# A change to a kernel

A Trainium2 kernel in Tile. Each change is traced through the code before it is run; then its result is given, and at the end why.

## The inputs

From the reference program:

~~~python
D_MODEL = 2048
BATCH = 1
SEQ = 256
DEPTH = 1
A_HEADS = 8
A_HEAD_DIM = 128
A_WIDTH = A_HEADS * A_HEAD_DIM
MOBA_BLOCK = 256
MOBA_TOPK = 3
MOBA_Q_CHUNK = 16
REL_BUCKETS = 32
REL_MAX_EXACT = 16
REL_MAX_DIST = 128
B_HEADS = 8
B_KEY_DIM = 128
B_VAL_DIM = 128
B_FWIDTH = B_HEADS * B_KEY_DIM
B_IWIDTH = B_HEADS * B_VAL_DIM
HGRN_CHUNK = 64
D_FF = ((8 * D_MODEL // 3 + 255) // 256) * 256
PLE_DIM = 256
NORM_EPS = 1e-6
IN_SIZES = (A_WIDTH, A_WIDTH, A_WIDTH, B_FWIDTH, B_FWIDTH, B_IWIDTH, B_IWIDTH, D_MODEL, D_MODEL)
IN_WIDTH = sum(IN_SIZES)
kernel_name = "hybrid_moba_hgrn2_gated_block"
_first_inputs = setup_inputs
_narrow_inputs = setup_inputs
_drawn_inputs = setup_inputs
def setup_inputs(seed: int = 0) -> dict:
    key = jax.random.key(seed)
    ks = jax.random.split(key, 16)
    def w(k, shape, fan_in):
        return jax.random.normal(k, shape, jnp.float32) * fan_in ** -0.5
    def gain(k, shape):
        return 1.0 + 0.01 * jax.random.normal(k, shape, jnp.float32)
    return {
        "x": jax.random.normal(ks[0], (BATCH, SEQ, D_MODEL), jnp.float32),
        "p": jax.random.normal(ks[1], (DEPTH, BATCH, SEQ, PLE_DIM), jnp.float32),
        "norm_mix": gain(ks[2], (DEPTH, D_MODEL)),
        "w_in": w(ks[3], (DEPTH, D_MODEL, IN_WIDTH), D_MODEL),
        "hgrn_norm": gain(ks[4], (DEPTH, B_IWIDTH)),
        "w_proj_a": w(ks[5], (DEPTH, A_WIDTH, D_MODEL), A_WIDTH),
        "w_proj_b": w(ks[6], (DEPTH, B_IWIDTH, D_MODEL), B_IWIDTH),
        "w_out": w(ks[7], (DEPTH, D_MODEL, D_MODEL), D_MODEL),
        "norm_ffn": gain(ks[8], (DEPTH, D_MODEL)),
        "w_gate_up": w(ks[9], (DEPTH, D_MODEL, 2 * D_FF), D_MODEL),
        "w_down": w(ks[10], (DEPTH, D_FF, D_MODEL), D_FF),
        "w_ple": w(ks[11], (DEPTH, PLE_DIM, D_MODEL), PLE_DIM),
        "w_ple_gate": w(ks[12], (DEPTH, D_MODEL, D_MODEL), D_MODEL),
        "rel_bias": 0.1 * jax.random.normal(ks[13], (REL_BUCKETS, A_HEADS), jnp.float32),
        "hgrn_lb_logits": 0.1 * jax.random.normal(ks[14], (DEPTH + 1, B_FWIDTH), jnp.float32),
        "norm_final": gain(ks[15], (D_MODEL,)),
    }
def setup_inputs(seed=0):
    import zlib
    import numpy as np
    out = dict(_first_inputs(seed))
    spreads = {}
    factors = {}
    for name, (base, spread) in spreads.items():
        noise = np.random.default_rng([zlib.crc32(name.encode()), seed]).standard_normal(out[name].shape)
        drawn = base * np.exp(spread * noise) if base else spread * noise
        out[name] = __import__('jax').numpy.asarray(drawn.astype(out[name].dtype))
    for name, factor in factors.items():
        out[name] = (out[name] * factor).astype(out[name].dtype)
    return out
def setup_inputs(seed=0):
    out = dict(_narrow_inputs(seed))
    wider = {'norm_mix': 8.38,
     'hgrn_norm': 12.0,
     'norm_ffn': 9.83,
     'rel_bias': 7.03,
     'norm_final': 6.19}
    for name, times in wider.items():
        mean = out[name].mean()
        out[name] = (mean + times * (out[name] - mean)).astype(out[name].dtype)
    return out
def setup_inputs(seed=0):
    import zlib
    import numpy as np
    out = dict(_drawn_inputs(seed))
    spreads = {}
    factors = {}
    for name, (base, spread) in spreads.items():
        noise = np.random.default_rng([zlib.crc32(name.encode()), seed]).standard_normal(out[name].shape)
        drawn = base * np.exp(spread * noise) if base else spread * noise
        out[name] = __import__('jax').numpy.asarray(drawn.astype(out[name].dtype))
    for name, factor in factors.items():
        out[name] = (out[name] * factor).astype(out[name].dtype)
    return out
~~~

## The kernel

This version passes the check below. Parts that the changes do not touch are left out, as marked.

~~~python
import math
from collections import deque
from contextlib import ExitStack
import numpy as np
import concourse.bass as bass
import concourse.tile as tile
from concourse import mybir
from concourse._compat import with_exitstack
from concourse.masks import make_identity
F32 = mybir.dt.float32
F32R = mybir.dt.float32r
AF = mybir.ActivationFunctionType
OP = mybir.AluOpType
AX = mybir.AxisListType
P = 128
D = 2048
# ... lines 17 to 24 left out
def bucket_onehot():
    n = np.arange(SEQ)[::-1]
    large = EXACT + np.floor(np.log(np.maximum(n, EXACT) / EXACT) / math.log(MAX_DIST / EXACT)
                             * (NBUCKET - EXACT) + 1e-9).astype(np.int64)
    b = np.where(n < EXACT, n, np.minimum(large, NBUCKET - 1))
    return (np.arange(NBUCKET)[:, None] == b[None, :]).astype(np.float32)
@with_exitstack
def hybrid_block_kernel(ctx: ExitStack, tc: tile.TileContext, x, p, norm_mix, w_in, hgrn_norm, w_proj_a,
# ... lines 33 to 39 stand in the diff
    wpool = ctx.enter_context(tc.tile_pool(name="wpool", bufs=1))
    dram = ctx.enter_context(tc.tile_pool(name="dram", bufs=1, space=bass.MemoryType.DRAM))
    pg = ctx.enter_context(tc.tile_pool(name="pg", bufs=4, space=bass.MemoryType.PSUM))
    pt = ctx.enter_context(tc.tile_pool(name="pt", bufs=2, space=bass.MemoryType.PSUM))
    pa = ctx.enter_context(tc.tile_pool(name="pa", bufs=2, space=bass.MemoryType.PSUM))
    ctx.enter_context(tc.manual_schedule())
    def region(i, shape, dtype=F32):
        return regs.tile(shape, dtype, tag=f"r{i}", name=f"r{i}")
# ... lines 48 to 52 left out
        return w.rearrange("a k n -> (a k) n") if len(w.shape) == 3 else w
    w_in, w_proj_a, w_proj_b, w_out, w_gate_up, w_down, w_ple, w_ple_gate = map(
        flat, (w_in, w_proj_a, w_proj_b, w_out, w_gate_up, w_down, w_ple, w_ple_gate))
    xd = x.rearrange("b (h p) d -> p (b h) d", p=P)
    pd = p.rearrange("a b (h p) d -> p (a b h) d", p=P)
    od = out.rearrange("b (h p) d -> p (b h) d", p=P)
    def rows(v):
        if len(v.shape) == 1:
# ... lines 61 to 68 stand in the diff
    def load_w(i):
        b, c = chunks[i]
        t = wpool.tile([P, 2, 512], F32, tag="raw", name="raw", bufs=RAW)
        b["raw"][c] = t
# ... lines 73 to 85 stand in the diff
            return
        b, c = chunks[i]
        for kt in (2 * c, 2 * c + 1):
# ... lines 89 to 125 stand in the diff
        return [stage(s) for s in range(n // 2)]
    def split_x(ps, d, j, g0=None, g1=None):
        if g0 is None:
            nc.scalar.copy(d[:, j:j + 2, 0, :], ps)
            nc.vector.tensor_tensor(out=d[:, j:j + 2, 1, :], in0=ps, in1=d[:, j:j + 2, 0, :].bitcast(F32),
                                    op=OP.subtract)
            return
        for k, g in enumerate((g0, g1)):
            nc.scalar.activation(d[:, j + k, 0, :], ps[:, k, :], AF.Copy, scale=g)
            nc.vector.scalar_tensor_tensor(d[:, j + k, 1, :], ps[:, k, :], g, d[:, j + k, 0, :].bitcast(F32),
                                           op0=OP.mult, op1=OP.subtract)
    def rstd(r, ss, count, n):
        v, t = small(n, "rs_v%d" % n), small(n, "rs_t%d" % n)
        nc.vector.tensor_scalar(v, ss, 1.0 / count, EPS, op0=OP.mult, op1=OP.add)
        nc.scalar.activation(t, v, AF.Sqrt)
        nc.vector.reciprocal(r, t)
        nc.vector.tensor_tensor(out=t, in0=r, in1=r, op=OP.mult)
        nc.vector.tensor_tensor(out=t, in0=t, in1=v, op=OP.mult)
        nc.vector.tensor_scalar(t, t, -0.5, 1.5, op0=OP.mult, op1=OP.add)
        nc.vector.tensor_tensor(out=r, in0=r, in1=t, op=OP.mult)
# ... lines 146 to 164 stand in the diff
    tok = {}
    def dest(key, reg, c):
        def get():
            if key not in tok:
                tok[key] = tok_tile(reg)
# ... lines 170 to 186 stand in the diff
        return (name, lambda kt: (store[kt // 4], kt % 4))
    fh = feats("h", hT)
    names = [("q", 8, 0), ("k", 9, 1024), ("v", 10, 2048), ("qb", 13, 3072), ("ib", 14, 5120),
             ("fb", 11, 4096), ("gb", 12, 6144)]
    for nm, reg, c0 in names:
        for c in range(2):
            d = dest(nm, reg, c)
# ... lines 194 to 202 stand in the diff
            lo_q.popleft()()
    for g, base in ((0, 7168), (1, 9216)):
        for c in range(4):
# ... lines 206 to 215 stand in the diff
    sig = lambda g, c, half: tok["sig", g, c // 2][:, half, (c % 2) * 512:(c % 2) * 512 + 512]
# ... lines 217 to 231 stand in the diff
            tok["x", i] = t = tok_tile(15 + i)
            for half in range(2):
# ... lines 234 to 240 stand in the diff
                hi_q.append(reload_x(c // 2))
        return go
    for c in range(4):
        block(w_proj_a, c * 512, ("ya", lambda kt: (yF[kt // 4], kt % 4)), ev_pa(c))
    for c in range(4):
# ... lines 246 to 259 stand in the diff
                hi_q.append(lambda: norm_r(r2, ss[1]))
        return go
    for c in range(4):
# ... lines 263 to 276 stand in the diff
        block(w_gate_up, j * 512, feats("x2", x2F), ev_g)
        block(w_gate_up, D_FF + j * 512, feats("x2", x2F), ev_u, done)
# ... lines 279 to 285 stand in the diff
                hi_q.append(load_final)
        return go
    def load_p():
        t = regs.tile([P, 2, SEQ], F32, tag="r17", name="p_in")
        nc.gpsimd.dma_start(t, pd)
        hi_q.extend(to_feat("p", 0, lambda k, half: t[:, half, k * P:k * P + P], lambda: pfeat, n=2))
    def load_final():
        tok["gf"] = t = region(8, [P, D])
# ... lines 294 to 320 stand in the diff
        b["nk"] = b["w"].shape[0] // P
        b["raw"], b["hl"] = {}, {}
        chunks.extend((b, c) for c in range(b["nk"] // 2))
    def attention():
        scale = 1.0 / math.sqrt(P)
        S = {}
        def head(h):
            q, k, v = tok["q"], tok["k"], tok["v"]
            hs = slice(h * P, h * P + P)
            def s1():
                ps = pt.tile([P, 2, SEQ], F32, name="tp")
                for i, t in enumerate((q, k)):
                    for half in range(2):
                        nc.tensor.transpose(ps[:, i, half * P:half * P + P], t[:, half, hs], ident)
                S["qk"] = regs.tile([P, 2, SEQ], F32, tag="r17", name="qkT")
                nc.scalar.copy(S["qk"], ps)
            def s2():
                ps = pa.tile([P, 512], F32, name="aux")
# ... lines 339 to 341 left out
                S["s"] = s = regs.tile([P, 384], F32, tag="r18", name="probs")
                m, z = S["mz"][:, 0, :], S["mz"][:, 1, :]
                G = tok["G"][:, h, :]
                cut = (slice(0, 128), slice(128, 384))
                nc.vector.scalar_tensor_tensor(s[:, cut[0]], ps[:, cut[0]], scale, G[:, 128:256],
                                               op0=OP.mult, op1=OP.add)
                nc.vector.scalar_tensor_tensor(s[:, cut[1]], ps[:, cut[1]], scale, G,
                                               op0=OP.mult, op1=OP.add)
# ... lines 350 to 355 left out
                for i in range(2):
                    nc.vector.tensor_scalar(s[:, cut[i]], s[:, cut[i]], z[:, i:i + 1], None, op0=OP.mult)
            def s3():
                ps = pt.tile([P, 2, SEQ], F32, name="tp")
                s = S["s"]
                nc.tensor.transpose(ps[:, 0, 0:P], s[:, 0:128], ident)
                nc.tensor.transpose(ps[:, 0, P:], s[:, 128:256], ident)
                nc.tensor.transpose(ps[:, 1, P:], s[:, 256:384], ident)
                S["pT"] = t = regs.tile([P, 384], F32, tag="r16", name="pT")
                nc.scalar.copy(t[:, 0:256], ps[:, 0, :])
                nc.vector.tensor_copy(t[:, 256:384], ps[:, 1, P:])
            def s4():
                ps = pa.tile([P, 512], F32, name="aux")
# ... lines 369 to 372 left out
                d = lazy(yF, h // 4, 4 + h // 4)()
                nc.scalar.copy(d[:, h % 4, 0, :], ps[:, 0:256])
                nc.vector.tensor_tensor(out=d[:, h % 4, 1, :], in0=ps[:, 0:256],
                                        in1=d[:, h % 4, 0, :].bitcast(F32), op=OP.subtract)
                ready.add(("ya", h))
                if h == HEADS - 1:
                    tok["attn_done"] = True
            return [s1, s2, s3, s4]
        def begin():
            S["mz"] = consts.tile([P, 2, 2], F32, name="mz")
# ... lines 383 to 386 left out
    def hgrn():
        W2 = HEADS * SEQ
        S = {}
# ... lines 390 to 392 left out
        def f_stage(g):
            def go():
                if g == 0:
                    S["F"], S["K"] = big(8), big(10)
                ps = pt.tile([P, 2, SEQ], F32, name="tp")
                for i in range(2):
                    h = 2 * g + i
                    for half in range(2):
                        nc.tensor.transpose(ps[:, i, half * P:half * P + P],
                                            tok["fb"][:, half, h * P:h * P + P], ident)
                for i in range(2):
                    h = 2 * g + i
                    nc.vector.tensor_scalar(S["F"][:, h, :], ps[:, i, :], oml_col(h), lb_col(h),
                                            op0=OP.mult, op1=OP.add)
                hs = slice(2 * g, 2 * g + 2)
                nc.vector.tensor_scalar(S["K"][:, hs, :], S["F"][:, hs, :], -1.0, 1.0,
                                        op0=OP.mult, op1=OP.add)
# ... lines 410 to 412 left out
            def go():
                v = S["F"][:, 4 * g:4 * g + 4, :]
                nc.scalar.activation(v, v, AF.Ln)
            return go
        L += [ln_stage(0), ln_stage(1)]
        def scan_stage(g):
            def go():
                if g == 0:
                    S["m"] = m = region(9, [P, 2 * SEQ])
                    nc.gpsimd.memset(m, 1.0)
                    nc.gpsimd.memset(m.rearrange("p (c t) -> p c t", t=64)[:, :, 0:1], 0.0)
                    S["b"] = big(11)
                hs = slice(2 * g, 2 * g + 2)
                nc.vector.tensor_tensor_scan(fl(S["b"][:, hs, :]), S["m"], fl(S["F"][:, hs, :]), 0.0,
                                             op0=OP.mult, op1=OP.add)
            return go
        L += [scan_stage(g) for g in range(4)]
        def e_stage(g):
            def go():
                if g == 0:
                    S["E"], S["dec"] = big(8), consts.tile([P, HEADS, 4], F32, name="dec")
                hs = slice(4 * g, 4 * g + 4)
                nc.scalar.activation(S["E"][:, hs, :], S["b"][:, hs, :], AF.Exp)
                nc.vector.tensor_copy(S["dec"][:, hs, :],
                                      S["E"][:, hs, :].rearrange("p h (c t) -> p h c t", t=64)[:, :, :, 63])
            return go
        def q_stage(g):
            def go():
                if g == 0:
                    S["q"] = big(9)
                ps = pt.tile([P, 2, SEQ], F32, name="tp")
                for i in range(2):
                    h = 2 * g + i
                    for half in range(2):
                        nc.tensor.transpose(ps[:, i, half * P:half * P + P],
                                            tok["qb"][:, half, h * P:h * P + P], ident)
                hs = slice(2 * g, 2 * g + 2)
                nc.vector.tensor_tensor(out=S["q"][:, hs, :], in0=ps, in1=S["E"][:, hs, :], op=OP.mult)
            return go
        def kd_stage(g):
            def go():
                if g == 0:
                    S["E2"], S["kd"] = big(8), big(13)
                hs = slice(4 * g, 4 * g + 4)
                e = S["E2"][:, hs, :]
                nc.scalar.activation(e, S["b"][:, hs, :], AF.Exp, scale=-1.0)
                nc.vector.tensor_tensor(out=S["kd"][:, hs, :], in0=S["K"][:, hs, :], in1=e, op=OP.mult)
            return go
        def ke_stage(g):
            def go():
                if g == 0:
                    S["E3"] = big(8)
                hs = slice(4 * g, 4 * g + 4)
                e, b, k = S["E3"][:, hs, :], S["b"][:, hs, :], S["K"][:, hs, :]
                c4 = lambda t: t.rearrange("p h (c t) -> p (h c) t", t=64)
                last = c4(b)[:, :, 63:64].to_broadcast([P, 16, 64])
                nc.vector.tensor_tensor(out=c4(e), in0=last, in1=c4(b), op=OP.subtract)
                nc.scalar.activation(e, e, AF.Exp)
                nc.vector.tensor_tensor(out=k, in0=k, in1=e, op=OP.mult)
# ... lines 472 to 474 left out
        def kt_stage(g):
            def go():
                if g == 0:
                    S["ke"] = tok_tile(8)
                half, h0 = divmod(4 * g, 8)
                ps = pt.tile([P, 4, P], F32, name="tp")
                for i in range(4):
                    nc.tensor.transpose(ps[:, i, :], S["K"][:, h0 + i, half * P:half * P + P], ident)
                nc.scalar.copy(S["ke"][:, half, h0 * P:h0 * P + 512], ps.rearrange("p h d -> p (h d)"))
            return go
        L += [kt_stage(g) for g in range(4)]
        def a_stage(h):
            def go():
                if h == 0:
                    S["o"], S["tmp"] = tok_tile(11), region(10, [P, 2, 512])
                    S["aT"] = consts.tile([P, 2, 2, 64], F32, name="aT")
                hs = slice(h * P, h * P + P)
                v = tok["ib"]
                ps = pa.tile([P, 512], F32, name="aux")
                p2 = pt.tile([P, 512], F32, name="tp")
                U = [ps[:, 128:256], p2[:, 0:128], ps[:, 256:384]]
                for c in range(4):
                    half, j = divmod(c, 2)
                    cs = slice(c * 64, c * 64 + 64)
                    rs = slice(j * 64, j * 64 + 64)
                    nc.tensor.matmul(ps[rs, half * 64:half * 64 + 64], lhsT=S["kd"][:, h, cs],
                                     rhs=S["q"][:, h, cs], start=True, stop=True)
                for c in range(3):
                    half, j = divmod(c, 2)
                    rs = slice(j * 64, j * 64 + 64)
                    nc.tensor.matmul(U[c], lhsT=S["ke"][rs, half, hs], rhs=v[rs, half, hs],
                                     start=True, stop=True)
                aT, st = S["aT"][:, h % 2], S["tmp"][:, h % 2]
                nc.vector.tensor_tensor(out=aT, in0=ps[:, 0:128].rearrange("p (c t) -> p c t", t=64),
                                        in1=S["mask"][:, None, :].to_broadcast([P, 2, 64]), op=OP.mult)
                nc.scalar.copy(st[:, 0:P], U[0])
                for c in (1, 2):
                    nc.vector.scalar_tensor_tensor(st[:, c * P:c * P + P], st[:, (c - 1) * P:c * P],
                                                   S["dec"][:, h, c:c + 1], U[c],
                                                   op0=OP.mult, op1=OP.add)
            return go
        def o_stage(h):
            def go():
                hs = slice(h * P, h * P + P)
                v = tok["ib"]
                aT, st = S["aT"][:, h % 2], S["tmp"][:, h % 2]
                ps = pa.tile([P, 512], F32, name="aux")
                for c in range(4):
                    half, j = divmod(c, 2)
                    rs = slice(j * 64, j * 64 + 64)
                    o = ps[rs, half * P:half * P + P]
                    nc.tensor.matmul(o, lhsT=aT[rs, half, :], rhs=v[rs, half, hs], start=True, stop=c == 0)
                    if c:
                        nc.tensor.matmul(o, lhsT=S["q"][:, h, c * 64:c * 64 + 64],
                                         rhs=st[:, (c - 1) * P:c * P], start=False, stop=True)
                nc.scalar.copy(S["o"][:, :, hs], ps[:, 0:256].rearrange("p (a d) -> p a d", a=2))
            return go
        def mask_stage():
            S["mask"] = m = consts.tile([P, 64], F32, name="causal")
# ... lines 534 to 538 left out
        L.append(mask_stage)
        for h in range(HEADS):
            L.append(a_stage(h))
            if h:
                L.append(o_stage(h - 1))
        L.append(o_stage(HEADS - 1))
        def sq_stage(half):
            def go():
                if half == 0:
                    S["sq"] = tok_tile(13)
                    S["ss"] = consts.tile([P, 16], F32, name="hss")
                    S["r"] = consts.tile([P, 16], F32, name="hr")
                nc.scalar.activation(S["sq"][:, half, :], S["o"][:, half, :], AF.Square)
                nc.vector.tensor_reduce(S["ss"][:, 8 * half:8 * half + 8],
                                        S["sq"][:, half, :].rearrange("p (h d) -> p h d", d=P),
                                        axis=AX.X, op=OP.add)
            return go
        def y_stage(g):
            def go():
                for i in range(4):
                    half, h = divmod(4 * g + i, 8)
                    hs = slice(h * P, h * P + P)
                    o = S["o"][:, half, hs]
                    nc.vector.scalar_tensor_tensor(o, o, S["r"][:, 8 * half + h:8 * half + h + 1],
                                                   tok["gb"][:, half, hs], op0=OP.mult, op1=OP.mult)
            return go
        L += [sq_stage(0), sq_stage(1), lambda: rstd(S["r"], S["ss"], P, 16)]
        L += [y_stage(g) for g in range(4)]
        for b in range(2):
# ... lines 568 to 607 stand in the diff
        nc.vector.tensor_tensor(out=m, in0=a, in1=b, op=OP.max)
        nc.vector.tensor_tensor(out=e0, in0=a, in1=m, op=OP.subtract)
        nc.vector.tensor_tensor(out=e1, in0=b, in1=m, op=OP.subtract)
        nc.scalar.activation(lbt[:, 0:2, :], lbt[:, 0:2, :], AF.Exp)
        nc.vector.tensor_tensor(out=m, in0=e0, in1=e1, op=OP.add)
        nc.vector.reciprocal(m, m)
        nc.vector.tensor_tensor(out=e0, in0=e0, in1=m, op=OP.mult)
        nc.vector.tensor_scalar(e1, e0, -1.0, 1.0, op0=OP.mult, op1=OP.add)
    lo_q.append(lb_stage)
    def bias_stage():
        ps = pa.tile([P, 512], F32, name="aux")
        nc.tensor.matmul(ps[0:HEADS, 0:SEQ], lhsT=rb, rhs=oh, start=True, stop=True)
        u = regs.tile([HEADS, 384], F32, tag="r17", name="u")
# ... lines 621 to 625 left out
    def rev_stage():
# ... lines 627 to 630 left out
        T["J"] = j = regs.tile([P, P], F32, tag="r18", name="antidiag")
        nc.gpsimd.memset(j, 0.0)
        nc.gpsimd.affine_select(out=j, in_=j, pattern=[[1, P]], compare_op=OP.not_equal, fill=1.0,
                                base=1 - P, channel_multiplier=1)
        tok["G"] = region(15, [P, HEADS, SEQ])
    def g_stage(i):
        def go():
            ps = pa.tile([P, 512], F32, name="aux")
            hs = slice(2 * i, 2 * i + 2)
            nc.tensor.matmul(ps, lhsT=T["J"], rhs=T["rev"][:, hs, :].rearrange("p h t -> p (h t)"),
# ... lines 641 to 672 stand in the diff
def kernel(**inputs):
    import numpy as _np
    import concourse.bacc as _bacc
    import concourse.tile as _tile
    from concourse import mybir as _mybir
    from concourse.bass_utils import run_bass_kernel_spmd as _run
    nc = _bacc.Bacc("TRN2", target_bir_lowering=False, num_devices=1)
# ... lines 680 to 682 left out
    for name, a in values.items():
        arrays[f"in_{name}_dram"] = a
        args.append(nc.dram_tensor(f"in_{name}_dram", a.shape, _mybir.dt.from_np(a.dtype), kind="ExternalInput").ap())
    for i, (shape, dtype) in enumerate(_OUTS):
        dt = _mybir.dt.from_np(_np.dtype(dtype))
        args.append(nc.dram_tensor(f"out_{i}_dram", shape, dt, kind="ExternalOutput").ap())
# ... lines 689 to 693 left out
~~~

## The check

Each version is built for the chip and then run in the instruction-level simulator with its race detector on. The run must end, and the outputs must be finite and agree with the reference within bounds. A version can fail by a data race, a semaphore race, a deadlock, NaN or inf, wrong values, a read of memory that it has not written, or a refusal by the build. The simulator fills memory that was never written with NaN and refuses most reads of bytes that still belong to an earlier tile. Tile gives a tile its slot at its first write; tiles of one tag take their slots in the order in which the code first writes them, while other ready work may be reordered; a deadlock over slots is found when the kernel is built.

## Change 1, to the kernel above

~~~diff
--- before.py
+++ after.py
@@ -33,7 +33,7 @@
                         w_proj_b, w_out, norm_ffn, w_gate_up, w_down, w_ple, w_ple_gate, rel_bias,
                         lb_logits, norm_final, onehot, out):
     nc = tc.nc
-    RAW, SPL = 5, 3
+    RAW, SPL, WARM = 5, 3, 10
     ahead = SPL - 1
     consts = ctx.enter_context(tc.tile_pool(name="consts", bufs=1))
     regs = ctx.enter_context(tc.tile_pool(name="regs", bufs=1))
@@ -61,8 +61,8 @@
             return v.rearrange("(r c) -> r c", c=P)
         return v.rearrange("a (r c) -> (a r) c", c=P)
     blocks = []
-    def block(w, col, feats, evac, done=None):
-        blocks.append(dict(w=w, col=col, feats=feats, evac=evac, done=done))
+    def block(w, col, feats, evac, done=None, keep=None):
+        blocks.append(dict(w=w, col=col, feats=feats, evac=evac, done=done, keep=keep))
     chunks = []
     hi_q, lo_q = deque(), deque()
     ready = set()
@@ -73,13 +73,20 @@
         w = b["w"]
         nc.sync.dma_start(t, w[c * 256:(c + 1) * 256, b["col"]:b["col"] + 512].rearrange(
             "(k p) n -> p k n", p=P))
-    def split_w(i):
+    def split_w(i, pieces=1):
         b, c = chunks[i]
         raw = b["raw"].pop(c)
-        hi = wpool.tile([P, 2, 512], F32R, tag="whi", name="whi", bufs=SPL)
-        lo = wpool.tile([P, 2, 512], F32R, tag="wlo", name="wlo", bufs=SPL)
-        nc.scalar.copy(hi, raw)
-        nc.vector.tensor_tensor(out=lo, in0=raw, in1=hi.bitcast(F32), op=OP.subtract)
+        if b["keep"]:
+            hl = regs.tile([P, 2, 2, 512], F32R, tag="r%d" % b["keep"][c], name="wkeep")
+            hi, lo = hl[:, 0], hl[:, 1]
+        else:
+            hi = wpool.tile([P, 2, 512], F32R, tag="whi", name="whi", bufs=SPL)
+            lo = wpool.tile([P, 2, 512], F32R, tag="wlo", name="wlo", bufs=SPL)
+        n = 2 // pieces
+        for k in range(0, 2, n):
+            ks = slice(k, k + n)
+            nc.scalar.copy(hi[:, ks], raw[:, ks])
+            nc.vector.tensor_tensor(out=lo[:, ks], in0=raw[:, ks], in1=hi[:, ks].bitcast(F32), op=OP.subtract)
         b["hl"][c] = (hi, lo)
     def ensure(i):
         if i >= len(chunks):
@@ -89,37 +96,38 @@
             key = b["feats"][0], kt
             while key not in ready:
                 (hi_q if hi_q else lo_q).popleft()()
-    def mm(i):
-        b, c = chunks[i]
-        hi, lo = b["hl"].pop(c)
+    def mm(b, c, halves, first=None):
+        hi, lo = b["hl"][c]
+        if c == 0:
+            b.setdefault("ps", {}).update({half: pg.tile([P, 512], F32, name="gemm") for half in halves})
         last = 2 * c + 2 == b["nk"]
+        todo = [(half, k, n) for half in halves for k in range(2) for n in range(3)]
         if c == 0:
-            b["ps"] = [pg.tile([P, 512], F32, name="gemm") for _ in range(2)]
-        for half in range(2):
-            for k in range(2):
-                kt = 2 * c + k
-                t, j = b["feats"][1](kt)
-                s = slice(half * P, half * P + P)
-                xh, xl = t[:, j, 0, s], t[:, j, 1, s]
-                for n, (a, m) in enumerate(((xh, hi), (xh, lo), (xl, hi))):
-                    nc.tensor.matmul(b["ps"][half], lhsT=a, rhs=m[:, k, :],
-                                     start=kt == 0 and n == 0, stop=last and k == 1 and n == 2)
+            todo.sort(key=lambda e: (e[1], e[2] == 2, e[0]))
+        begun, left = set(), {half: 6 for half in halves}
+        for half, k, n in todo:
+            t, j = b["feats"][1](2 * c + k)
+            s = slice(half * P, half * P + P)
+            x = t[:, j, n == 1, s]
+            w = (hi, hi, lo)[n][:, k, :]
+            left[half] -= 1
+            nc.tensor.matmul(b["ps"][half], lhsT=x, rhs=w, start=c == 0 and half not in begun,
+                             stop=last and not left[half])
+            begun.add(half)
         if last:
-            for half in range(2):
-                b["evac"](half, b["ps"][half])
-            del b["ps"]
+            b["evac"]([(half, b["ps"].pop(half)) for half in halves])
             if b["done"]:
-                b["done"]()
+                b["done"](halves)
     ident = consts.tile([P, P], F32, name="ident")
     small = lambda n, name: consts.tile([P, n], F32, name=name)
-    def to_feat(name, kt0, src, dst, gain=None, n=4):
+    def to_feat(name, kt0, src, dst, gain=None, n=4, j0=0):
         def stage(s):
             def go():
                 ps = pt.tile([P, 2, SEQ], F32, name="tp")
                 for k in range(2):
                     for half in range(2):
                         nc.tensor.transpose(ps[:, k, half * P:half * P + P], src(2 * s + k, half), ident)
-                split_x(ps, dst(), 2 * s, gain and gain(2 * s), gain and gain(2 * s + 1))
+                split_x(ps, dst(), j0 + 2 * s, gain and gain(2 * s), gain and gain(2 * s + 1))
                 ready.add((name, kt0 + 2 * s))
                 ready.add((name, kt0 + 2 * s + 1))
             return go
@@ -146,19 +154,19 @@
     junk = consts.tile([P, 512], F32, name="junk")
     def sumsq(src, acc):
         nc.scalar.activation(junk, src, AF.Square, accum_out=acc)
-    def norm_r(r, ssb):
-        s = small(2, "ss2")
+    def norm_r(r, ssb, n=2):
+        s = small(n, "ss_%d" % n)
         nc.vector.tensor_reduce(s, ssb, axis=AX.X, op=OP.add)
-        rstd(r, s, D, 2)
-    ss = [consts.tile([P, 2, 4], F32, name=f"ss_{i}") for i in range(3)]
+        rstd(r, s, D, n)
+    ss = [consts.tile([P, 2, 4], F32, name=f"ssq_{i}") for i in range(3)]
     r1, r2, r3 = (small(2, f"r_{i}") for i in range(3))
     T = {}
-    vrow = consts.tile([56, P], F32, name="vrow")
-    vec = consts.tile([P, 56], F32, name="vec")
+    vrow = consts.tile([40, P], F32, name="vrow")
+    vec = consts.tile([P, 40], F32, name="vec")
     lbt = consts.tile([P, 4, 8], F32, name="lbt")
     pfeat = consts.tile([P, 2, 2, SEQ], F32R, name="pfeat")
     rb = consts.tile([NBUCKET, HEADS], F32, name="rb")
-    G_MIX, G_FFN, G_HGRN, LB = 0, 16, 32, 40
+    G_FFN, G_HGRN, LB = 0, 16, 24
     col = lambda base, j: vec[:, base + j:base + j + 1]
     lb_col = lambda h: lbt[:, 0, h:h + 1]
     oml_col = lambda h: lbt[:, 1, h:h + 1]
@@ -170,17 +178,19 @@
             return tok[key]
         return lambda half: get()[:, half, c * 512:c * 512 + 512]
     def evac_scaled(d):
-        def go(half, ps):
+        def go(pss):
             while "r1" not in tok:
                 hi_q.popleft()()
-            if half == 0:
-                nc.scalar.activation(d(half), ps, AF.Copy, scale=r1[:, 0:1])
-            else:
-                nc.vector.tensor_scalar(d(half), ps, r1[:, 1:2], None, op0=OP.mult)
+            for half, ps in pss:
+                if half == 0:
+                    nc.scalar.activation(d(half), ps, AF.Copy, scale=r1[:, 0:1])
+                else:
+                    nc.vector.tensor_scalar(d(half), ps, r1[:, 1:2], None, op0=OP.mult)
         return go
     def evac_act(d, fn):
-        def go(half, ps):
-            nc.scalar.activation(d(half), ps, fn, scale=r1[:, half:half + 1])
+        def go(pss):
+            for half, ps in pss:
+                nc.scalar.activation(d(half), ps, fn, scale=r1[:, half:half + 1])
         return go
     hT = {}
     def feats(name, store):
@@ -194,9 +204,9 @@
             fn = {"fb": AF.Sigmoid, "gb": AF.Silu}.get(nm)
             done = None
             if nm == "v" and c == 1:
-                done = lambda: lo_q.extend(attention())
+                done = lambda halves: lo_q.extend(attention())
             if nm == "gb" and c == 1:
-                done = lambda: lo_q.extend(hgrn())
+                done = lambda halves: lo_q.extend(hgrn())
             block(w_in, c0 + c * 512, fh, evac_act(d, fn) if fn else evac_scaled(d), done)
     def before_gates():
         while lo_q and not tok.get("attn_done"):
@@ -206,10 +216,9 @@
             d = dest(("sig", g, c // 2), 15 + 2 * g + c // 2, c % 2)
             ev = evac_act(d, AF.Sigmoid)
             if g == 0 and c == 0:
-                def ev0(half, ps, ev=ev):
-                    if half == 0:
-                        before_gates()
-                    ev(half, ps)
+                def ev0(pss, ev=ev):
+                    before_gates()
+                    ev(pss)
                 block(w_in, base, fh, ev0)
             else:
                 block(w_in, base + c * 512, fh, ev)
@@ -217,15 +226,17 @@
     yF, mF, x2F, x3F, aF = {}, {}, {}, {}, {}
     lazy = lambda store, b, reg: (lambda: store[b] if b in store else store.setdefault(b, feat_tile(reg)))
     def ev_pa(c):
-        def go(half, ps):
-            s = sig(0, c, half)
-            nc.vector.tensor_tensor(out=s, in0=ps, in1=s, op=OP.mult)
+        def go(pss):
+            for half, ps in pss:
+                s = sig(0, c, half)
+                nc.vector.tensor_tensor(out=s, in0=ps, in1=s, op=OP.mult)
         return go
     def ev_pb(c):
-        def go(half, ps):
-            s, a = sig(1, c, half), sig(0, c, half)
-            nc.vector.tensor_tensor(out=s, in0=ps, in1=s, op=OP.mult)
-            nc.vector.tensor_tensor(out=a, in0=a, in1=s, op=OP.add)
+        def go(pss):
+            for half, ps in pss:
+                s, a = sig(1, c, half), sig(0, c, half)
+                nc.vector.tensor_tensor(out=s, in0=ps, in1=s, op=OP.mult)
+                nc.vector.tensor_tensor(out=a, in0=a, in1=s, op=OP.add)
         return go
     def reload_x(i):
         def go():
@@ -234,7 +245,7 @@
                 nc.gpsimd.dma_start(t[:, half, :], xd[:, half, i * 1024:(i + 1) * 1024])
         return go
     def mixed(c):
-        def go():
+        def go(halves):
             hi_q.extend(to_feat("mix", 4 * c, lambda k, half: sig(0, c, half)[:, k * P:k * P + P],
                                 lazy(mF, c, c)))
             if c % 2:
@@ -246,14 +257,15 @@
         block(w_proj_b, c * 512, ("yb", lambda kt: (yF[2 + kt // 4], kt % 4)), ev_pb(c), mixed(c))
     xs = lambda c, half: tok["x", c // 2][:, half, (c % 2) * 512:(c % 2) * 512 + 512]
     def residual(c, acc=None):
-        def go(half, ps):
-            s = xs(c, half)
-            nc.vector.tensor_tensor(out=s, in0=ps, in1=s, op=OP.add)
-            if acc is not None:
-                sumsq(s, acc[:, half, c:c + 1])
+        def go(pss):
+            for half, ps in pss:
+                s = xs(c, half)
+                nc.vector.tensor_tensor(out=s, in0=ps, in1=s, op=OP.add)
+                if acc is not None:
+                    sumsq(s, acc[:, half, c:c + 1])
         return go
     def after_out(c):
-        def go():
+        def go(halves):
             hi_q.extend(to_feat("x2", 4 * c, lambda k, half: xs(c, half)[:, k * P:k * P + P],
                                 lazy(x2F, c, 4 + c), gain=lambda k: col(G_FFN, 4 * c + k)))
             if c == 3:
@@ -263,14 +275,15 @@
         block(w_out, c * 512, feats("mix", mF), residual(c, ss[1]), after_out(c))
     def ffn(j):
         st = {}
-        def ev_g(half, ps):
-            if half == 0:
-                st["s"] = regs.tile([P, 2, 512], F32, tag="r%d" % (17 + j % 2), name="ffn_s")
-            nc.scalar.activation(st["s"][:, half, :], ps, AF.Silu, scale=r2[:, half:half + 1])
-        def ev_u(half, ps):
-            s = st["s"][:, half, :]
-            nc.vector.scalar_tensor_tensor(s, ps, r2[:, half:half + 1], s, op0=OP.mult, op1=OP.mult)
-        def done():
+        def ev_g(pss):
+            st["s"] = regs.tile([P, 2, 512], F32, tag="r%d" % (17 + j % 2), name="ffn_s")
+            for half, ps in pss:
+                nc.scalar.activation(st["s"][:, half, :], ps, AF.Silu, scale=r2[:, half:half + 1])
+        def ev_u(pss):
+            for half, ps in pss:
+                s = st["s"][:, half, :]
+                nc.vector.scalar_tensor_tensor(s, ps, r2[:, half:half + 1], s, op0=OP.mult, op1=OP.mult)
+        def done(halves):
             reg = 8 + j if j < 7 else j - 7
             hi_q.extend(to_feat("act", 4 * j, lambda k, half: st["s"][:, half, k * P:k * P + P],
                                 lazy(aF, j, reg)))
@@ -279,7 +292,7 @@
     for j in range(D_FF // 512):
         ffn(j)
     def after_down(c):
-        def go():
+        def go(halves):
             hi_q.extend(to_feat("x3", 4 * c, lambda k, half: xs(c, half)[:, k * P:k * P + P],
                                 lazy(x3F, c, 4 + c)))
             if c == 3:
@@ -294,27 +307,67 @@
         nc.gpsimd.dma_start(t, bass.AP(tensor=norm_final.tensor, offset=norm_final.offset,
                                        ap=[[0, P], [1, D]]))
     for c in range(4):
-        def dn(c=c):
+        def dn(halves, c=c):
             if c == 0:
                 hi_q.append(load_p)
-            after_down(c)()
+            after_down(c)(halves)
         block(w_down, c * 512, feats("act", aF), residual(c), dn)
     def final(c):
         st = {}
-        def ev_p(half, ps):
+        cs = slice(c * 512, c * 512 + 512)
+        def ev_p(pss):
+            t = regs.tile([P, 2, 2, 512], F32, tag=("r9", "r10", "r17", "r18")[c], name="ple")
+            st["u"], st["g"] = t[:, 0], t[:, 1]
+            for half, ps in pss:
+                nc.scalar.copy(st["u"][:, half, :], ps)
+        def ev_g(pss):
+            for half, ps in pss:
+                nc.scalar.activation(st["g"][:, half, :], ps, AF.Sigmoid)
+            for half, ps in pss:
+                g, u, s = st["g"][:, half, :], st["u"][:, half, :], xs(c, half)
+                nc.vector.tensor_tensor(out=g, in0=g, in1=u, op=OP.mult)
+                nc.vector.tensor_tensor(out=s, in0=s, in1=g, op=OP.add)
+                sumsq(s, ss[2][:, half, c:c + 1])
+        def gain(half):
+            def go():
+                s = xs(c, half)
+                nc.vector.tensor_tensor(out=s, in0=s, in1=tok["gf"][:, cs], op=OP.mult)
+            return go
+        def scaled(half):
+            def go():
+                r = r3[:, half:half + 1]
+                s = xs(c, half)
+                if c == 3:
+                    nc.vector.scalar_tensor_tensor(s, s, r, tok["gf"][:, cs], op0=OP.mult, op1=OP.mult)
+                elif c == 2:
+                    nc.vector.tensor_scalar(s, s, r, None, op0=OP.mult)
+                else:
+                    nc.scalar.activation(s, s, AF.Copy, scale=r)
+                nc.sync.dma_start(od[:, half, cs], s)
+            return go
+        def done(halves):
+            if c < 3:
+                tail.extend(gain(half) for half in range(2))
+                tails.append(scaled)
+                return
+            half = halves[0]
+            nc.scalar.activation(rs_warm, rs_warm, AF.Sqrt)
+            rows_r = [lambda: norm_r(r3[:, half:half + 1], ss[2][:, half:half + 1, :], 1)]
+            todo = rows_r + [scaled(half)] + [f(half) for f in tails]
             if half == 0:
-                st["u"] = regs.tile([P, 2, 512], F32, tag="r%d" % (9 + c % 2), name="ple_u")
-                st["g"] = regs.tile([P, 2, 512], F32, tag="r%d" % (11 + c % 2), name="ple_g")
-            nc.scalar.copy(st["u"][:, half, :], ps)
-        def ev_g(half, ps):
-            g, u, s = st["g"][:, half, :], st["u"][:, half, :], xs(c, half)
-            nc.scalar.activation(g, ps, AF.Sigmoid)
-            nc.vector.tensor_tensor(out=g, in0=g, in1=u, op=OP.mult)
-            nc.vector.tensor_tensor(out=s, in0=s, in1=g, op=OP.add)
-            sumsq(s, ss[2][:, half, c:c + 1])
-            nc.vector.tensor_tensor(out=s, in0=s, in1=tok["gf"][:, c * 512:c * 512 + 512], op=OP.mult)
+                hi_q.extend(tail)
+                hi_q.extend(todo)
+            else:
+                while hi_q:
+                    hi_q.popleft()()
+                for f in todo:
+                    f()
         block(w_ple, c * 512, ("p", lambda kt: (pfeat, kt)), ev_p)
-        block(w_ple_gate, c * 512, feats("x3", x3F), ev_g)
+        block(w_ple_gate, c * 512, feats("x3", x3F), ev_g, done,
+              keep=(0, 1, 2, 3, 11, 12, 13, 14) if c == 3 else None)
+    tail, tails = [], []
+    rs_warm = small(1, "rs_warm")
+    nc.gpsimd.memset(rs_warm, 1.0)
     for c in range(4):
         final(c)
     for b in blocks:
@@ -568,40 +621,50 @@
             L += to_feat("yb", 4 * b, lambda k, half, b=b: S["o"][:, half, (4 * b + k) * P:(4 * b + k) * P + P],
                          lazy(yF, 2 + b, 6 + b), gain=lambda k, b=b: col(G_HGRN, 4 * b + k))
         return L
+    zero = consts.tile([P, 512], mybir.dt.bfloat16, name="zero")
+    nc.vector.memset(zero, 0.0)
+    mixrow = consts.tile([16, P], F32, name="mixrow")
+    mixcol = consts.tile([P, 16], F32, name="mixcol")
+    nc.scalar.dma_start(mixrow, rows(norm_mix))
     for i in range(2):
         tok["x0", i] = tok_tile(15 + i)
-    x0 = lambda c, half: tok["x0", c // 2][:, half, (c % 2) * 512:(c % 2) * 512 + 512]
-    def load_x(c):
-        for half in range(2):
-            nc.sync.dma_start(x0(c, half), xd[:, half, c * 512:c * 512 + 512])
-    load_x(0)
-    nc.gpsimd.dma_start(vrow[0:16, :], rows(norm_mix))
-    load_w(0)
-    load_w(1)
-    load_x(1)
+    x0 = lambda c, half: tok["x0", c // 4][:, half, (c % 4) * 256:(c % 4) * 256 + 256]
+    for c in range(8):
+        nc.sync.dma_start(tok["x0", c // 4][:, :, (c % 4) * 256:(c % 4) * 256 + 256],
+                          xd[:, :, c * 256:c * 256 + 256])
+        if c < RAW:
+            load_w(c)
     make_identity(nc, ident)
-    nc.gpsimd.dma_start(vrow[16:32, :], rows(norm_ffn))
-    nc.gpsimd.dma_start(vrow[32:40, :], rows(hgrn_norm))
-    nc.gpsimd.dma_start(vrow[40:56, :], rows(lb_logits))
-    load_w(2)
-    load_w(3)
-    load_x(2)
-    load_w(4)
-    load_x(3)
+    nc.gpsimd.dma_start(vrow[0:16, :], rows(norm_ffn))
+    nc.gpsimd.dma_start(vrow[16:24, :], rows(hgrn_norm))
+    nc.gpsimd.dma_start(vrow[24:40, :], rows(lb_logits))
     nc.gpsimd.dma_start(rb, rel_bias)
     oh = regs.tile([NBUCKET, SEQ], F32, tag="r18", name="onehot")
     nc.gpsimd.dma_start(oh, onehot)
+    nc.scalar.activation(junk[:, 0:8], zero[:, 0:8], AF.Square)
+    warm = pa.tile([P, 512], F32, name="aux")
+    for i in range(WARM):
+        nc.tensor.matmul(warm, lhsT=zero[:, 0:P], rhs=zero, start=True, stop=True)
     ps = pa.tile([P, 512], F32, name="aux")
-    nc.tensor.transpose(ps[:, 0:56], vrow, ident[0:56, 0:56])
-    nc.vector.tensor_copy(vec, ps[:, 0:56])
-    for c in range(4):
-        hi_q.extend(to_feat("h", 4 * c, lambda k, half, c=c: x0(c, half)[:, k * P:k * P + P],
-                            lazy(hT, c, c), gain=lambda k, c=c: col(G_MIX, 4 * c + k)))
-        def sq(c=c):
+    nc.tensor.transpose(ps[:, 0:16], mixrow, ident[0:16, 0:16])
+    nc.vector.tensor_copy(mixcol, ps[:, 0:16])
+    def vec_stage():
+        ps = pa.tile([P, 512], F32, name="aux")
+        nc.tensor.transpose(ps[:, 0:40], vrow, ident[0:40, 0:40])
+        nc.vector.tensor_copy(vec, ps[:, 0:40])
+    nop = lambda: None
+    for c in range(8):
+        hi_q.extend(to_feat("h", 2 * c, lambda k, half, c=c: x0(c, half)[:, k * P:k * P + P],
+                            lazy(hT, c // 2, c // 2), n=2, j0=2 * (c % 2),
+                            gain=lambda k, c=c: mixcol[:, 2 * c + k:2 * c + k + 1]))
+    def sq(c):
+        def go():
             for half in range(2):
-                sumsq(x0(c, half), ss[0][:, half, c:c + 1])
-        hi_q.append(sq)
+                sumsq(tok["x0", c // 2][:, half, (c % 2) * 512:(c % 2) * 512 + 512], ss[0][:, half, c:c + 1])
+        return go
+    hi_q.extend(sq(c) for c in range(4))
     hi_q.append(lambda: (norm_r(r1, ss[0]), tok.update(r1=True)))
+    lo_q.append(vec_stage)
     def lb_stage():
         a, b = vec[:, LB:LB + 8], vec[:, LB + 8:LB + 16]
         m, e0, e1 = lbt[:, 3, :], lbt[:, 0, :], lbt[:, 1, :]
@@ -641,32 +704,28 @@
                              start=True, stop=True)
             nc.vector.tensor_copy(tok["G"][:, hs, :].rearrange("p h t -> p (h t)"), ps)
         return go
-    lo_q.extend([bias_stage, rev_stage] + [g_stage(i) for i in range(4)])
-    loaded = 5
+    lo_q.extend([bias_stage] + [nop] * 4 + [rev_stage] + [nop] * 5 + [g_stage(i) for i in range(4)])
+    loaded = RAW
     for i in range(ahead):
         ensure(i)
-        split_w(i)
+        split_w(i, 2 if i == 0 else 1)
     for i in range(len(chunks)):
+        b, c = chunks[i]
         if i + ahead < len(chunks):
             split_w(i + ahead)
         while loaded < len(chunks) and loaded <= i + ahead + RAW:
             load_w(loaded)
             loaded += 1
         ensure(i + 1)
-        mm(i)
-        if hi_q:
-            hi_q.popleft()()
-        elif lo_q:
-            lo_q.popleft()()
-    norm_r(r3, ss[2])
-    for half in range(2):
-        for i in range(2):
-            t = tok["x", i][:, half, :]
-            if i == 0:
-                nc.scalar.activation(t, t, AF.Copy, scale=r3[:, half:half + 1])
-            else:
-                nc.vector.tensor_scalar(t, t, r3[:, half:half + 1], None, op0=OP.mult)
-            nc.sync.dma_start(od[:, half, i * 1024:(i + 1) * 1024], t)
+        q = hi_q or lo_q
+        task = q.popleft() if q else nop
+        mm(b, c, (0,) if b["keep"] else (0, 1))
+        task()
+    for c in range(b["nk"] // 2):
+        for _ in range(1 if c < 4 else 3):
+            if hi_q:
+                hi_q.popleft()()
+        mm(b, c, (1,))
 _INS = ['x', 'p', 'norm_mix', 'w_in', 'hgrn_norm', 'w_proj_a', 'w_proj_b', 'w_out', 'norm_ffn', 'w_gate_up',
         'w_down', 'w_ple', 'w_ple_gate', 'rel_bias', 'hgrn_lb_logits', 'norm_final']
 _OUTS = [((1, 256, 2048), 'float32')]
~~~

### Trace

Step 1. Hunks, in order.
- Constants: `WARM` = 10 is added.
- `block`: gains `keep`.
- `split_w`: `pieces`, plus kept weight tiles `[P,2,2,512]` on tags r0-r3 and r11-r14.
- `mm(b, c, halves)`: product order, start/stop flags, and `ps` as a dict over `gemm` banks. Evac is called once with a list and `done` with halves.
- `to_feat`: `j0`.
- `norm_r`: takes `n`, `ss` tiles are renamed, `vrow`/`vec` shrink to 40.
- Evac functions take lists.
- `final`: `ple` tiles on r9, r10, r17, r18, with gain, scale and store moved to queued tasks.
- Prologue: `mixrow`, `mixcol`, eight x loads of 256 columns, warm matmuls, one-stage `h` features, `sq` tasks queued after all of them, `vec_stage`.
- Main loop: the task is popped before `mm` and run after it. A second pass computes half 1 of the last block.

Step 2. `mm` products. `x = t[:, j, n == 1, s]` and `(hi, hi, lo)[n]` give xh·hi, xl·hi, xh·lo, the same three as before. At c=0 the sort key (k, n==2, half) interleaves two halves, but each half has its own 2 KiB bank. `start=c == 0 and half not in begun` fires once per half. A group needs `first_mm` on its first matmul only, per the Trainium skill's PSUM page, so this holds. `left[half]` runs from 6 to 0 and stop falls on the sixth matmul of the last chunk. Accumulation is sound.

Step 3. `gemm` slots. There are four banks, two per ordinary block, evacuated right after the last chunk. In the final block one bank serves half 0 and one serves half 1. `b["ps"].pop(half)` empties the dict entry, and `update` at the second pass's c=0 adds half 1. No name is missing.

Step 4. Kept weights. D_FF = 5632, so j runs 0..10, with `aF` on r8-r14 for j 0..6 and r0-r3 for j 7..10. Their last readers are the `w_down` matmuls. The last block's chunk 0 is split two chunks ahead, at the last chunk of gate block c=2, long after `w_down`. Each tile is 2·2·512·4 = 8192 bytes, the same as `region(8, [P, D])`. `b["hl"][c]` is no longer popped, so the second pass finds it.

Step 5. `ple` tags. r9 and r10 held `aF` 1 and 2. r17 held `p_in`, consumed by the `p` feature stages that `ensure` demands before `w_ple` runs. r18 held `ffn_s` of j=9, read by its `act` stages. All old readers precede the new first writes in code order.

Step 6. Tail. The half-0 `done` queues 6 gains, then `norm_r`, `scaled` for c=3 and three more `scaled`: 11 tasks. The second pass can pop 4·1 + 4·3 = 16. Half 1's `done` also flushes `hi_q` first. `sumsq` for each c precedes its gain, and c=3 multiplies by `gf` inside `scaled`. Every (half, c) slice is stored once.

Step 7. Prologue names. `mixrow` is loaded before its transpose, and `mixcol` is written from `ps[:, 0:16]` before any `h` stage. `vec` is written by `vec_stage`, first in `lo_q`, ahead of `lb_stage`, which reads columns 24..39. The warm matmuls read `zero` after its memset.

Step 8. Queue contents at start. `hi_q` receives eight one-stage lists H0..H7 (`n=2`, so `range(n // 2)` is one), then Q0..Q3 from `hi_q.extend(sq(c) for c in range(4))`, then N, the lambda with `norm_r(r1, ss[0])` and `tok.update(r1=True)`. That is 13 tasks.

Step 9. First trips. `ensure(0)` runs H0 and `ensure(1)` runs H1 in the prologue.
- i=0: `ensure(1)` is satisfied. `task` = H2 is popped, `mm` runs, then H2 runs.
- i=1: `ensure(2)` needs kt 4 and 5, made ready by H2. Task is H3.
- i=k: task is H(k+2), so i=5 runs H7.
- i=6: `ensure(7)` needs kt 14 and 15, ready. Task is Q0, run after `mm`.
- i=7: `ensure(8)` is block 1 chunk 0, ready. `task = q.popleft()` takes Q1, not yet run.

Step 10. Does anything in `mm` at i=7 depend on the popped Q1? `w_in` has 16 k-tiles, so chunk 7 is `last` and `b["evac"]` runs inside `mm`. Block 0 is q c=0 with `evac_scaled`: `while "r1" not in tok: hi_q.popleft()()`. The queue now holds Q2, Q3, N. It executes Q2 and Q3, then N. Only after `mm` returns does `task()` issue Q1.

Step 11. Consequence. Qc writes `ss[0][:, half, c:c + 1]` through `accum_out`. N's `tensor_reduce(s, ssb, axis=AX.X)` reads all four columns for both halves. Columns 0, 2 and 3 have been written; column 1 is written only by Q1, which comes later in program order. No memset covers `ss[0]` in the printed lines. Tile tracks dependencies in the order traced, so Q1's later write is ordered after the read and cannot supply it. The reduce therefore reads unwritten bytes, filled with NaN. Were that read let through, `rstd` would carry NaN into `r1` and every projection scaled by it. In the old loop `mm(i)` ran before any pop, so no popped task could be outstanding during evac.

Step 12. The same pattern at `before_gates`. Attention is queued at i=47 and holds about 33 tasks. The gate evac is at i=119, so attention is complete and the loop does nothing. `r2` is consumed eight chunks after its task is queued. No second instance appears there.

Step 13. Weighing. The fault sits in straight build-time Python order, so it occurs on every schedule, in the first block. The root event is a read of two never-written columns of `ss[0]`; NaN downstream would be its symptom. A report worded as NaN is the nearest alternative. The forecast is a failure by an unwritten read.

Verdict before the run: it reads memory that it has not written, or goes out of bounds (chance of passing: 4 in 100).

### Result

The version read memory that it had not written, or went out of bounds.

~~~text
RuntimeError: Attempt to read data for sbuf tensor ssq_0_79 (id: 8) accessed memory that's partially uninitialized
~~~

## Trying a fix

Steps 9 to 11 found this fault: `ssq_0_79` is `ss[0]`, whose column 1 waits in the popped `task` while `evac_scaled` drains to `norm_r`. The choice of queue can stay before `mm`, but the task must remain queued there so that any drain meets it; this also covers `before_gates`.

~~~diff
--- before.py
+++ after.py
@@ -719,7 +719,8 @@
         ensure(i + 1)
         q = hi_q or lo_q
-        task = q.popleft() if q else nop
+        pending = len(q)
         mm(b, c, (0,) if b["keep"] else (0, 1))
-        task()
+        if pending and q:
+            q.popleft()()
     for c in range(b["nk"] // 2):
         for _ in range(1 if c < 4 else 3):
~~~

At i=7 the drain now runs Q1, Q2, Q3 and N in order, so all four columns are written before the reduce. The queue is then empty and the guard skips the pop. Elsewhere the same front task runs after `mm` as before, and a queue that was empty stays untouched. No tile or byte is added. The remaining risk is a fault in the later kept-weight pass or the tail, which this failure would have hidden. Chance of passing: 88 in 100.

The patched version passed the check.

The pass confirms that the reduce of `ss[0]` in the simulated run now follows its writes, and that the kept-weight pass and the tail hid no second fault that the check reports; the patched version was not run on a chip. The patch cures the order. It gives up only holding Q1 past the evacuation at i=7, where no task then runs after `mm`. "any drain meets it" is too wide: only a drain of the same queue does. The simulated pass does not show that `before_gates` needed covering.

## Why change 1 failed

The deciding rule is in the code: a loop that drains a queue until a flag is set sees only what is still in that queue. Before the change, `mm(i)` ran first and each popped task was called at once, so no task was outstanding during an evacuation, and the queue's own order kept every `sumsq` ahead of the norm.

A chip would be harmed too (not run): the reduce would sum leftover SBUF bytes into `r1`, which scales the input projections.

The trace in hindsight. The forecast before the first run was right, by the right cause; steps 9 to 11 decided it. Recounted: 8 + 4 + 1 = 13 tasks at the start, 11 tail tasks against 16 pops, attention queued at i=47 and the gate evac at i=119. The result settles that the checker objects at the read, before any NaN is reported. Step 12's view that `before_gates` has no second instance agrees with the count: 71 trips, i=48 to 118, finish before that evacuation, for about 33 tasks. The patched version leaves that loop as it was and passes, as do the kept weights, the `ple` tiles and the tail of steps 4 to 6, which the failing run had left open.

To carry over. When a change pops a task before a call and runs it afterwards, check whether anything inside that call runs tasks from the same queue. The held task is then overtaken, which is a fault where an overtaking task depends on it.
